# A change to a kernel

A Trainium2 kernel in Tile. Each change is traced through the code before it is run; then its result is given, and at the end why.

## The inputs

From the reference program:

~~~python
D_MODEL = 2048
BATCH = 1
SEQ = 256
DEPTH = 1
DEC_BATCH = 8
DEC_SEQ = 1
PAST_LEN = 2048
PAGE_SIZE = 128
D_MIX = D_MODEL
D_A = D_MIX // 2
D_B = D_MIX - D_A
H_A = 4
DK = D_A // H_A
DV = D_A // H_A
G_B = 8
CONV_W = 3
D_FF = 5504
CHUNK = 64
GATE_CAP = 15.0
EPS = 1e-6
D_IN_TOT = 4 * D_A + 2 * H_A + 3 * D_B
kernel_name = "hymba_mlstm_shortconv_macaron_step"
_drawn_inputs = setup_inputs
def setup_inputs(seed: int = 0) -> dict:
    key = jax.random.key(seed)
    ks = iter(jax.random.split(key, 32))
    f32 = jnp.float32
    def nrm(shape, scale):
        return jax.random.normal(next(ks), shape, f32) * scale
    def gain(shape):
        return 1.0 + nrm(shape, 0.05)
    b_in = jax.random.normal(next(ks), (DEPTH, H_A), f32) * 0.1
    b_fg = 3.0 + jax.random.normal(next(ks), (DEPTH, H_A), f32) * 0.1
    return {
        "x_prompt": nrm((BATCH, SEQ, D_MODEL), 1.0),
        "x_sample": nrm((DEC_BATCH, DEC_SEQ, D_MODEL), 1.0),
        "state_mlstm_C": nrm((DEPTH, DEC_BATCH, H_A, DK, DV), 0.1),
        "state_mlstm_n": nrm((DEPTH, DEC_BATCH, H_A, DK), 0.1),
        "state_mlstm_m": nrm((DEPTH, DEC_BATCH, H_A), 1.0),
        "state_conv": nrm((DEPTH, DEC_BATCH, CONV_W - 1, D_B), 1.0),
        "norm_ffn1": gain((DEPTH, D_MODEL)),
        "ffn1_gate": nrm((DEPTH, D_MODEL, D_FF), D_MODEL ** -0.5),
        "ffn1_up": nrm((DEPTH, D_MODEL, D_FF), D_MODEL ** -0.5),
        "ffn1_down": nrm((DEPTH, D_FF, D_MODEL), D_FF ** -0.5),
        "norm_mix": gain((DEPTH, D_MODEL)),
        "w_in": nrm((DEPTH, D_MODEL, D_IN_TOT), D_MODEL ** -0.5),
        "b_gates": jnp.concatenate([b_in, b_fg], axis=-1),
        "conv_w": nrm((DEPTH, CONV_W, D_B), CONV_W ** -0.5),
        "conv_b": nrm((DEPTH, D_B), 0.02),
        "norm_mlstm": gain((DEPTH, D_A)),
        "norm_conv": gain((DEPTH, D_B)),
        "w_out": nrm((DEPTH, D_MIX, D_MODEL), D_MIX ** -0.5),
        "norm_ffn2": gain((DEPTH, D_MODEL)),
        "ffn2_gate": nrm((DEPTH, D_MODEL, D_FF), D_MODEL ** -0.5),
        "ffn2_up": nrm((DEPTH, D_MODEL, D_FF), D_MODEL ** -0.5),
        "ffn2_down": nrm((DEPTH, D_FF, D_MODEL), D_FF ** -0.5),
        "norm_final": gain((D_MODEL,)),
    }
def setup_inputs(seed=0):
    import zlib
    import numpy as np
    out = dict(_drawn_inputs(seed))
    spreads = {}
    factors = {'conv_b': 4.82, 'norm_mlstm': 3.775, 'norm_ffn2': 3.65}
    for name, (base, spread) in spreads.items():
        noise = np.random.default_rng([zlib.crc32(name.encode()), seed]).standard_normal(out[name].shape)
        drawn = base * np.exp(spread * noise) if base else spread * noise
        out[name] = __import__('jax').numpy.asarray(drawn.astype(out[name].dtype))
    for name, factor in factors.items():
        out[name] = (out[name] * factor).astype(out[name].dtype)
    return out
~~~

## The kernel

This version passes the check below. Parts that the changes do not touch are left out, as marked.

~~~python
from contextlib import ExitStack
import concourse.bass as bass
import concourse.tile as tile
from concourse import mybir
from concourse.masks import make_identity
from concourse._compat import with_exitstack
# ... lines 7 to 12 stand in the diff
KB = D // 128
SEQ = 256
NS = 8
T = SEQ + NS
DFF = 5504
NFB = DFF // 128
HALVES = (range(0, 22), range(22, NFB))
DA = 1024
# ... lines 21 to 24 left out
WK = 8
WARM = 29
SW, SX, S3 = 2.0**14, 2.0**8, 2.0**8
SA = {"1": 2.0**9, "2": 2.0**7}
SEEN = 16
SUMS = (2.0**20, 2.0**60)
SQUARES = (2.0, 2.0**29)
NSTAT = 320
SPANS = [slice(128, T), slice(0, 128)]
# ... lines 34 to 41 stand in the diff
V_ML, V_NC, V_CB, V_CW = 64, 72, 80, 88
NV = 112
Q, K, V, O, GB, GC, XC = (8 * i for i in range(7))
def head_blocks(hd):
    return [p + 2 * hd + i for p in (Q, K, V) for i in range(2)]
def conv_blocks(cb):
    return [GC + cb, XC + cb, GB + cb]
MIX_ORDER = "h0 c0 h1 c1 c2 h2 c3 c4 h3 c5 c6 c7 o0 o1 o2 o3 o4 o5 o6 o7".split()
# ... lines 50 to 72 stand in the diff
    ffn("1", 2)
    add("gates", a["wg"], KB, 64)
    for item in MIX_ORDER:
        for b in mix_blocks(item):
            add(("in", b), a["win"][b], KB)
    half = KB // 2
    for k0 in (0, half):
        for db in range(2):
            add(("out", db), a["wout"][db][:, k0 : k0 + half], half)
    for db in range(2, KB):
        add(("out", db), a["wout"][db], KB)
    ffn("2", 0)
    return plan
def hymba_step(tc: tile.TileContext, a: dict):
    nc = tc.nc
    with tc.tile_pool(name="shared", bufs=1) as pool:
# ... lines 89 to 102 left out
def step(ctx: ExitStack, tc: tile.TileContext, a: dict, shared, bad=None):
# ... lines 104 to 106 left out
    half_size = bad is not None
    PART = F16 if half_size else F32R
    sw, sx, s3 = (SW, SX, S3) if half_size else (1.0, 1.0, 1.0)
    sa = SA if half_size else {"1": 1.0, "2": 1.0}
    AHEAD = 5 if half_size else 2
    queue = nc.gpsimd if half_size else nc.sync
    side = nc.gpsimd if half_size else nc.vector
    const = ctx.enter_context(tc.tile_pool(name="const", bufs=1))
    hpool = ctx.enter_context(tc.tile_pool(name="hpool", bufs=1))
    xpool = ctx.enter_context(tc.tile_pool(name="xpool", bufs=1))
    wpool = ctx.enter_context(tc.tile_pool(name="wpool", bufs=3))
    tmp = ctx.enter_context(tc.tile_pool(name="tmp", bufs=2))
    psum = ctx.enter_context(tc.tile_pool(name="psum", bufs=4, space=PSUM))
    vecs = const.tile([128, NV], F32, name="vecs")
    h = []
    hpair, hfour = [], []
    for kb in range(0, KB, 4):
# ... lines 124 to 140 left out
    if half_size:
        for _ in range(WARM):
            idle = psum.tile([128, 512], F32, tag="ps", name="idle", bufs=8)
            nc.tensor.matmul(idle[:, :128], ones16, ones16, start=True, stop=True)
    zeros = const.tile([128, SEQ], F32, name="zeros")
    nc.vector.memset(zeros, 0.0)
    rs, eps = {}, {}
    for n, g in ((D, 1.0 / (sw * sx)), (D, 1.0), (HD, 1.0), (128, 1.0)):
        rs[n, g] = s = (g / (2.0 * n)) ** (1.0 / 3.0)
        eps[n, g] = const.tile([128, 1], F32, name=f"eps{n}_{g}")
        nc.vector.memset(eps[n, g], EPS / (s * s))
    gains = vecs
    if half_size:
        gains = const.tile([128, V_FIN], F32, name="gains")
    if half_size:
        make_identity(nc, ident)
        nc.gpsimd.memset(beyond, 1.0)
        nc.gpsimd.affine_select(
# ... lines 159 to 165 stand in the diff
            nc.scalar.activation(dst, src, AF.Copy, scale=scale)
        else:
            nc.scalar.copy(dst, src)
    def low(dst, src, hi, scale=1.0):
        hi = hi if half_size else hi.bitcast(F32)
        if half_size or not isinstance(scale, float):
            nc.vector.scalar_tensor_tensor(
                dst, src, scale, hi, op0=ALU.mult, op1=ALU.subtract
            )
        else:
            nc.vector.tensor_tensor(dst, src, hi, op=ALU.subtract)
    def fetch():
        if not plan:
            return
        key, src, n, m, several = plan.pop(0)
# ... lines 181 to 188 stand in the diff
        lows = []
        for src, (h_, l_), cols in pairs:
            h_, l_ = h_[:, :n, cols], l_[:, :n, cols]
            src = src[:, :, : cols.stop - cols.start]
# ... lines 193 to 208 stand in the diff
    def tick(step=None):
        if step is None:
            seq[0] = int(seq[0]) + 1
        else:
            seq[0] += step
        for fn, args in agenda.pop(seq[0], []):
            fn(*args)
    def bank():
        return psum.tile([128, 512], F32, tag="ps", name="ps", bufs=8)
    def three(ps, wh, wl, xk, first, last):
        nc.tensor.matmul(ps, wh, xk[:, 0, :], start=first, stop=False)
        nc.tensor.matmul(ps, wh, xk[:, 1, :], start=False, stop=False)
        nc.tensor.matmul(ps, wl, xk[:, 0, :], start=False, stop=last)
    def product(key, x, order, m=128):
        tick()
        ps = bank()[:m, :T]
        k, half = 0, 0.5
        while k < len(order):
            while plan and len(ready) + len(held) < AHEAD:
                fetch()
            got, hi, lo, n = ready.pop(0)
            assert got == key, (got, key)
            for i in range(n):
                three(
                    ps, hi[:, i, :m], lo[:, i, :m], x[order[k]], k == 0, k == len(order) - 1
                )
# ... lines 235 to 325 stand in the diff
        for k0 in range(0, KB, WK):
            while plan and len(ready) + len(held) < AHEAD:
                fetch()
            got, hi, lo, n = ready.pop(0)
            assert got == key and n == WK, (got, key, n)
            for k in range(0, n, 4):
                for term, (w, part) in enumerate(((hi, 0), (hi, 1), (lo, 0))):
                    for c in range(4):
                        nc.tensor.matmul(
                            ps[32 * c : 32 * c + 32], w[:, k + c, :32],
                            x[k0 + k + c][:, part, :], start=(k0 + k + term == 0),
                            stop=(k0 + k + 4 == KB and term == 2), tile_position=(0, 32 * c),
                        )
            if k0 + n < KB:
                fetch()
        return ps
    def products2(keys, x, order):
        ps = [bank()[:, :T] for _ in keys]
        k = 0
        while k < len(order):
            tick()
            for j, key in enumerate(keys):
                while plan and len(ready) + len(held) < AHEAD:
                    fetch()
                got, hi, lo, n = ready.pop(0)
# ... lines 351 to 361 left out
    def products_by_span(keys, x, order, spans):
# ... lines 363 to 366 left out
        held = {key: [] for key in keys}
        for _ in range(len(ready) + len(plan)):
            if not ready:
                fetch()
            tile_ = ready.pop(0)
# ... lines 372 to 388 left out
    def products4(x, ahead):
        ps = [bank()[:, :T] for _ in range(4)]
        ahead(FIRST[0])
        fetch()
        for g, (k0, nk, j0, nj) in enumerate(FIRST):
# ... lines 394 to 399 left out
            _, hi, lo, _ = ready.pop(0)
            for n, (w, part) in enumerate(((hi, 0), (hi, 1), (lo, 0))):
                for k in range(nk):
                    for j in range(nj):
                        nc.tensor.matmul(
                            ps[j0 + j], w[:, nk * j + k, :], x[k0 + k][:, part, :],
                            start=(k0 + k + n == 0), stop=(k0 + k == KB - 1 and n == 2),
                        )
        return ps
    def t264(tag, bufs=2, p=128):
        return tmp.tile([p, T], F32, tag=tag, name=tag, bufs=bufs)
    def split(dst, src, scale):
        high(dst[:, 0, :], src, scale)
        low(dst[:, 1, :], src, dst[:, 0, :], scale)
    stat = squares = None
    stats, norms, verdicts = [], [], []
    if half_size:
        stat = const.tile([128, NSTAT], F32, name="stat")
        nc.gpsimd.memset(stat, 2.0 * SUMS[0])
# ... lines 419 to 424 stand in the diff
            stats.append(j)
            for r in rows or [slice(0, 128)]:
                nc.vector.tensor_reduce(
                    stat[r, j : j + 1], ps[r, n - SEEN : n], axis=mybir.AxisListType.X,
                    op=ALU.add, apply_absolute_value=True,
                )
    def watch_norm(ssum):
        if half_size:
            j = 2 * len(norms)
            norms.append(j)
            for i, op in enumerate((ALU.min, ALU.add)):
# ... lines 436 to 441 stand in the diff
        ok = tmp.tile([128, 3, n], F32, tag="okp", name="okp", bufs=1)
        nc.vector.scalar_tensor_tensor(
            ok[:, 0], one, PAIR_RATIO, other, op0=ALU.mult, op1=ALU.is_ge
        )
        nc.vector.scalar_tensor_tensor(
            ok[:, 1], other, PAIR_RATIO, one, op0=ALU.mult, op1=ALU.is_ge
        )
        nc.vector.memset(ok[:, 2], 1.0)
# ... lines 450 to 455 stand in the diff
        verdicts.append(all_ok)
    def judge(x, bounds):
        n = x.shape[-1]
        ok = tmp.tile([128, NSTAT], F32, tag="ok", name="ok", bufs=1)[:, :n]
        nc.vector.tensor_scalar(ok, x, bounds[0], None, op0=ALU.is_ge)
        nc.vector.scalar_tensor_tensor(
            ok, x, bounds[1], ok, op0=ALU.is_le, op1=ALU.mult
        )
        all_ok = const.tile([128, 1], F32, name=f"verdict{len(verdicts)}")
        nc.vector.tensor_reduce(all_ok, ok, axis=mybir.AxisListType.X, op=ALU.min)
        verdicts.append(all_ok)
    def rsqrt(out, ssum, n, g=1.0, later=False):
        s = rs[n, g]
        w = ssum.shape[-1]
        narrow = w <= NS
        def part(tag):
            if narrow:
                return tmp.tile([128, NS], F32, tag=tag + "8", name=tag + "8", bufs=2)
# ... lines 474 to 493 left out
        ps = bank()[:, : src[0].shape[-1]]
# ... lines 495 to 497 left out
    class Norm:
        def __init__(self, tag, col):
            self.tag, self.col, self.x, self.acc = tag, col, [None] * KB, None
            self.forms = []
        def block(self, kb):
            self.cut(kb)
            self.square(kb)
        def cut(self, kb):
            x = xpool.tile([128, 2, T], PART, tag=f"x{kb}", name=f"x{self.tag}{kb}")
            gain = gains[:, self.col + kb : self.col + kb + 1]
            if half_size and self.col == V_N1 and kb == 0:
                nc.vector.tensor_scalar(
                    x[:, 0, :], h[0], vecs[:, self.col : self.col + 1], sx, op0=ALU.mult,
                    op1=ALU.mult,
                )
                nc.vector.tensor_scalar_mul(gains, vecs[:, :V_FIN], sx)
                low(x[:, 1, :], h[0], x[:, 0, :], gain)
            else:
                split(x, h[kb], gain)
# ... lines 517 to 539 stand in the diff
            side.tensor_tensor(sq, h[kb], h[kb], op=ALU.mult)
            if new:
                self.acc = sq
            else:
                side.tensor_tensor(self.acc, self.acc, sq, op=ALU.add)
        def square_pairs(self, pool, pairs):
            for i in pairs:
                sq = pool.tile([128, 2, T], F32, tag=f"f{i}", name=f"sq{i}")
                nc.scalar.activation(sq, hpair[i], AF.Square)
                if i == 0:
                    self.acc = sq
                elif half_size and i == 4:
                    self.more = sq
                elif half_size and i == 5:
                    side.tensor_tensor(self.more, self.more, sq, op=ALU.add)
                else:
                    nc.vector.tensor_tensor(self.acc, self.acc, sq, op=ALU.add)
                if half_size and i == KB // 2 - 1:
                    nc.vector.tensor_tensor(self.acc, self.acc, self.more, op=ALU.add)
        def finish_span(self, cols, *rest):
            self.ssum = column_sums(self.acc[:, cols], *rest)
            newton = rsqrt(self.r[:, cols], self.ssum, D, later=True)
            if half_size:
                j = len(stats)
                stats.append(j)
                nc.scalar.activation(
                    t264("ta")[:, : cols.stop - cols.start], self.ssum, AF.Copy, scale=2.0**10,
# ... lines 567 to 569 left out
        def finish(self, *rest):
            self.r = t264("rstd", 1)
            if len(self.acc.shape) == 3:
                rest += (self.acc[:, 1],)
                self.acc = self.acc[:, 0]
            self.ssum = column_sums(self.acc, *rest)
            rsqrt(self.r, self.ssum, D, 1.0 / (sw * sx))
            at(2, watch_norm, self.ssum)
    def ffn(layer, norm, done, start=None, end=None):
        with ExitStack() as stack:
            apool = stack.enter_context(tc.tile_pool(name=f"act_{norm.tag}", bufs=1))
            norm.fpool = fpool = stack.enter_context(
# ... lines 582 to 619 stand in the diff
                    nc.scalar.activation(sg, z[:, 0], AF.Silu)
# ... lines 621 to 639 stand in the diff
                    if first:
                        norm.finish()
                        first = False
                    zg = t264("ta")
                    nc.vector.tensor_tensor(zg, pg, norm.r, op=ALU.mult)
                    watch(pg)
                    sg = t264("tb")
                    nc.scalar.activation(sg, zg, AF.Silu)
                    pu = gate_up(j, "u")
                    zu = t264("tc")
# ... lines 650 to 662 stand in the diff
                        for n, ps in enumerate(ps4):
                            early[n // 2, "gu"[n % 2]] = ps
                        for step, pairs in ((0, (0, 1)), (1, (2, 3)), (1.5, (4, 5)), (2, (6, 7))):
                            at(step, norm.square_pairs, fpool, pairs)
                        tick(0)
# ... lines 668 to 707 stand in the diff
        if j0 == 0:
            if k0:
                nc.sync.dma_start(
                    hpair[k0 // 2][:, k0 % 2 : k0 % 2 + n, :], a["xt"][:, k0 : k0 + n, :]
                )
            for kb in range(k0, k0 + n):
                n1.cut(kb)
# ... lines 715 to 721 stand in the diff
        bank=bank, at=at, tick=tick, queue=queue, side=side,
        beyond=beyond, half_size=half_size,
        watch=watch, high=high, low=low, PART=PART, s3=s3,
        out_scale=1.0 / (sw * s3),
    ))
    nf = Norm("f", V_FIN)
    spans = SPANS if half_size else [slice(0, T)]
    nf.r = t264("rstd", 1)
    def gained(kb, cols):
        gain = vecs[:, V_FIN + kb : V_FIN + kb + 1]
        nc.scalar.activation(h[kb][:, cols], h[kb][:, cols], AF.Copy, scale=gain)
    def done(kb):
        nf.square(kb)
        gained(kb, slice(0, T))
    def scaled(k0, n, cols, dma):
        t = hfour[k0 // 4][:, k0 % 4 : k0 % 4 + n, cols]
        r = nf.r[:, cols].unsqueeze(1).to_broadcast([128, n, cols.stop - cols.start])
        nc.vector.tensor_tensor(t, t, r, op=ALU.mult)
        dma.dma_start(a["yt"][:, k0 : k0 + n, cols], t)
    def end(keys, act, order, scale):
        sums, late = [], []
        def early_span(cols, sums):
            nf.finish_span(cols, *sums)()
            gained(KB - 1, cols)
            for k0 in range(0, KB - 4, 4):
                scaled(k0, 4, cols, nc.sync)
            late.append(cols)
        for key, cols, ps in products_by_span(keys, act, order, spans):
            db = key[-1]
            t = h[db][:, cols]
            nc.vector.scalar_tensor_tensor(t, ps, scale, t, op0=ALU.mult, op1=ALU.add)
            sq = t264("sq")[:, : cols.stop - cols.start]
            nc.vector.tensor_tensor(sq, t, t, op=ALU.mult)
            sums.append(sq)
            if cols is spans[0]:
                watch(ps)
            if db < KB - 1:
                gained(db, cols)
            elif cols is not spans[-1]:
                at(1.5, early_span, cols, sums)
                sums = []
        newton = nf.finish_span(cols, *sums)
        gained(KB - 1, cols)
        for c in late:
            scaled(KB - 4, 4, c, nc.sync)
        newton()
    early = []
    def judge_early():
        early.append(len(stats))
        judge(stat[:, : early[0]], SUMS)
        judge(squares, SQUARES)
        judge(twins.rearrange("p g n -> p (g n)"), SUMS)
        judge_pairs(twins)
    def judge_late():
        late = stat[:, early[0] : len(stats)]
        n = len(stats) - early[0]
        ok = tmp.tile([128, 2, n], F32, tag="ok", name="ok", bufs=1)
        nc.vector.tensor_scalar(ok[:, 0], late, SUMS[0], None, op0=ALU.is_ge)
        count = const.tile([128, 1], F32, name="count")
        nc.vector.scalar_tensor_tensor(
            ok[:, 1], late, SUMS[1], ok[:, 0], op0=ALU.is_le, op1=ALU.mult, accum_out=count
        )
        ps = bank()[:1, :1]
        for i, v in enumerate(verdicts):
            nc.tensor.matmul(ps, v, ones[:, :1], start=(i == 0), stop=False)
# ... lines 787 to 793 stand in the diff
    if half_size:
        counted, least = judge_late()
        scaled(4, 4, cols, nc.scalar)
        nc.vector.tensor_scalar(bad, counted, least, None, op0=ALU.is_lt)
        tc.no_sync_barrier()
        tc.mark_branch_hint_location("held", "LikelyTaken", engines=BRANCHING)
        tc.no_sync_barrier()
    else:
        scaled(4, 4, cols, nc.scalar)
    for k0, n, dma in ((8, 4, nc.sync), (12, 2, nc.scalar), (14, 2, nc.sync)):
        scaled(k0, n, cols, dma)
def mix(tc, a, nm, n2, h, e):
    nc = tc.nc
    const, tmp, psum, vecs, zeros, ones = (
        e["const"], e["tmp"], e["psum"], e["vecs"], e["zeros"], e["ones"])
    ident, bg = e["ident"], e["bg"]
    product, split, rsqrt, column_sums, t264 = (
        e["product"], e["split"], e["rsqrt"], e["column_sums"], e["t264"])
    bank, at, tick, queue, side = e["bank"], e["at"], e["tick"], e["queue"], e["side"]
    watch, high, low, PART = e["watch"], e["high"], e["low"], e["PART"]
    all_k = range(KB)
    def project(b, out=None, tag="ta"):
        ps = product(("in", b), nm.x, all_k)
        z = out if out is not None else t264(tag)
        nc.vector.tensor_tensor(z, ps, nm.r, op=ALU.mult)
# ... lines 819 to 827 left out
    mp = inner.enter_context(tc.tile_pool(name="mixp", bufs=1))
# ... lines 829 to 832 left out
    if e["half_size"]:
        rows64 = mp.tile([128, 64], F32, name="rows64")
        nc.vector.memset(rows64, 0.0)
        for g in range(2):
            nc.vector.tensor_reduce(
                rows64[:, 32 * g : 32 * g + 16],
                ident.rearrange("p (c g r) -> p g r c", c=4, g=2)[:, g],
                axis=mybir.AxisListType.X, op=ALU.add,
            )
        beside = e["product_beside"]("gates", nm.x)
        parts = t264("tb")
# ... lines 844 to 904 left out
        for sb in range(2):
# ... lines 906 to 909 left out
        for sb in range(2):
# ... lines 911 to 927 left out
        nc.scalar.activation(em, ms, AF.Exp, scale=-1.0)
# ... lines 929 to 931 left out
    for n, fn in (
        (2, gates_cap), (3, gates_log), (3, gates_series), (4, gates_rows), (5.5, gates_by_token)
    ):
        at(n, fn)
    class Head:
# ... lines 937 to 1172 left out
        def sample_update(self, n):
            rb, c = self.rb[n], self.c[n]
            for b in range(2):
                col = SEQ + 2 * n + b
# ... lines 1177 to 1190 left out
        def sample_output(self, n):
            for b in range(2):
                col = SEQ + 2 * n + b
# ... lines 1194 to 1198 left out
        def squares(self):
            self.sq = mp.tile([128, 2, NS], F32, tag="sq8", name="sq8")
            nc.scalar.activation(self.sq, ha[self.hd][:, :, SEQ:T], AF.Square)
        def norm(self):
            self.rs = mp.tile([128, NS], F32, tag="rs8", name="rs8")
            sums = column_sums(self.sq[:, 0, :], self.sq[:, 1, :])
            self.newton = rsqrt(self.rs, sums, HD, later=True)
        def scale(self):
# ... lines 1207 to 1211 left out
    class Conv:
# ... lines 1213 to 1236 left out
        def col(self, j):
# ... lines 1238 to 1254 left out
        def sums(self):
            self.rs = t264("rs")
            self.newton = rsqrt(self.rs, column_sums(self.sq), 128, later=True)
        def scale(self):
            self.newton()
            col = vecs[:, V_NC + self.cb : V_NC + self.cb + 1]
# ... lines 1261 to 1263 left out
        def high(self):
            high(x3[8 + self.cb][:, 0, :], self.y, e["s3"])
        def low(self):
            t = x3[8 + self.cb]
            low(t[:, 1, :], self.y, t[:, 0, :], e["s3"])
    class Gate:
        def __init__(self, ob):
            self.ob = ob
            self.z = project(O + ob, tag="zo" if e["half_size"] else "ta")
            steps = (1, 1.5, 2, 2) if ob == last[-1] else (1.5, 2, 2.5, 3)
# ... lines 1274 to 1292 left out
    last = [int(item[1]) for item in MIX_ORDER[n:]]
# ... lines 1294 to 1302 left out
    with tc.tile_pool(name="x3a", bufs=1, reuse_waits="tile") as x3p:
# ... lines 1304 to 1314 left out
        order = list(range(8, 16)) + list(range(8))
        for db, ps in enumerate(e["products2"]([("out", 0), ("out", 1)], x3, order)):
            result(db, ps)
        for db in range(2, KB):
# ... lines 1319 to 1328 left out
def kernel(**inputs):
# ... lines 1330 to 1346 left out
    order = list(range(8, 16)) + list(range(8))
# ... lines 1348 to 1392 left out
~~~

## The check

Each version is built for the chip and then run in the instruction-level simulator with its race detector on. The run must end, and the outputs must be finite and agree with the reference within bounds. A version can fail by a data race, a semaphore race, a deadlock, NaN or inf, wrong values, a read of memory that it has not written, or a refusal by the build. The simulator fills memory that was never written with NaN and refuses most reads of bytes that still belong to an earlier tile. Tile gives a tile its slot at its first write; tiles of one tag take their slots in the order in which the code first writes them, while other ready work may be reordered; a deadlock over slots is found when the kernel is built.

## Change 1, to the kernel above

~~~diff
--- before.py
+++ after.py
@@ -7,6 +7,7 @@
 F32 = mybir.dt.float32
 F32R = mybir.dt.float32r
 F16 = mybir.dt.float16
+BF16 = mybir.dt.bfloat16
 AF = mybir.ActivationFunctionType
 ALU = mybir.AluOpType
 D = 2048
@@ -34,8 +35,15 @@
 BRANCHING = [getattr(mybir.EngineType, e) for e in ("SP", "Activation", "PE", "DVE")]
 FIRST = [(k, 1, 0, 4) for k in range(4)]
 FIRST += [(k, 2, j, 2) for k in range(4, KB, 2) for j in (0, 2)]
-SEVEN = {n: list(range(j, 22, 3)) + list(range(22, NFB, 3)) for n, j in (("1", 10), ("2", 7))}
-PAIRS = sum(len(v) for v in SEVEN.values())
+GU_SEVEN = {
+    n: [j for half in starts for j in half]
+    for n, starts in (
+        ("1", (range(7, 22, 5), range(9, 22, 5), range(22, NFB - 1, 5), range(24, NFB - 1, 5))),
+        ("2", (range(5, 22, 5), range(7, 22, 5), range(22, NFB - 1, 5), range(24, NFB - 1, 5))),
+    )
+}
+DOWN_SEVEN = {("1", 0): (1, 3, 5, 7), ("1", 1): (1, 3, 5, 6), ("2", 0): (1, 3, 5, 7), ("2", 1): (1, 3, 4)}
+PAIRS = sum(len(v) for v in GU_SEVEN.values()) + sum(len(v) for v in DOWN_SEVEN.values())
 TH = T // 2
 PAIR_RATIO, TOKEN_RATIO = 2.0**6, 2.0**16
 V_N1, V_MIX, V_N2, V_FIN = 0, 16, 32, 48
@@ -50,23 +58,34 @@
 def mix_blocks(item):
     n = int(item[1])
     return {"h": head_blocks, "c": conv_blocks, "o": lambda ob: [O + ob]}[item[0]](n)
-def weight_plan(a, apart=None):
+def weight_plan(a, sevens):
     plan = []
     def add(key, src, n, m=128):
         parts = -(-n // WK)
         cut = [n * i // parts for i in range(parts + 1)]
         for k0, k1 in zip(cut, cut[1:]):
             plan.append((key, src[:, k0:k1, :], k1 - k0, m, 1))
+    def beside(key, one, other, n):
+        for k0 in range(0, n, WK):
+            for w in (one, other):
+                plan.append((key, w[:, k0 : min(k0 + WK, n), :], min(WK, n - k0), 128, 1))
     def ffn(layer, first):
         gu, d = a[f"w{layer}gu"], a[f"w{layer}d"]
         for half, blocks in enumerate(HALVES):
             for j in blocks:
-                if j >= first and (apart is None or j not in apart[layer]):
+                if sevens and j in GU_SEVEN[layer]:
+                    beside((layer, "gu", j), gu[j, 0], gu[j, 1], KB)
+                elif j >= first:
                     add((layer, "g", j), gu[j, 0], KB)
                     add((layer, "u", j), gu[j, 1], KB)
-            for db in range(KB):
-                b0, b1 = blocks[0], blocks[-1] + 1
-                add((layer, "d", half, db), d[db][:, b0:b1, :], b1 - b0)
+            b0, b1 = blocks[0], blocks[-1] + 1
+            for db in range(0, KB, 2):
+                one, other = (d[i][:, b0:b1, :] for i in (db, db + 1))
+                if sevens and db // 2 in DOWN_SEVEN[layer, half]:
+                    beside((layer, "dd", half, db), one, other, b1 - b0)
+                else:
+                    add((layer, "d", half, db), one, b1 - b0)
+                    add((layer, "d", half, db + 1), other, b1 - b0)
     four = a["w1gu"][0:2].rearrange("j g p k m -> p (j g) k m")
     for k0, nk, j0, nj in FIRST:
         plan.append(("four", four[:, j0 : j0 + nj, k0 : k0 + nk, :], nj * nk, 128, nj))
@@ -159,7 +178,7 @@
             beyond, beyond, pattern=[[1, SEQ]], compare_op=ALU.is_gt, fill=0.0, base=0,
             channel_multiplier=-1,
         )
-    plan = weight_plan(a, SEVEN if half_size else None)
+    plan = weight_plan(a, half_size)
     ready = []
     def high(dst, src, scale=1.0):
         if half_size or not isinstance(scale, float):
@@ -181,8 +200,8 @@
         raw = wpool.tile([128, WK, 128], F32, tag="wraw", name="wraw", bufs=AHEAD + 1)[:, :n, :m]
         dst = raw.rearrange("p (f k) m -> p f k m", f=several) if several > 1 else raw
         nc.sync.dma_start(dst, src)
-        hi = wpool.tile([128, WK, 128], PART, tag="whi", name="whi", bufs=AHEAD + 1)
-        lo = wpool.tile([128, WK, 128], PART, tag="wlo", name="wlo", bufs=AHEAD + 1)
+        parts = wpool.tile([128, 2, WK, 128], PART, tag="w", name="w", bufs=AHEAD + 1)
+        hi, lo = parts[:, 0], parts[:, 1]
         pairs = [(raw, (hi, lo), slice(0, m))]
         if half_size and key == "gates":
             pairs = [(raw[:, :, 32 * g :], (hi, lo), slice(16 * g, 16 * g + 16)) for g in (0, 1)]
@@ -193,16 +212,28 @@
             high(h_, src, sw)
             lows.append((l_, src, h_, sw))
         release()
-        held.append((lows, (key, hi, lo, n)))
+        held.append((lows, (key, hi, lo, n), parts))
         if not lag[0]:
             release()
     held, lag = [], [False]
     def release():
-        for lows, tile_ in held:
+        for lows, tile_, parts in held:
             for x in lows:
                 low(*x)
             ready.append(tile_)
+            if tile_[0][1] in ("gu", "dd"):
+                beside.append(parts)
+                if len(beside) == 2:
+                    sums.append(weight_sums(*beside, tile_[3] // 2))
+                    beside.clear()
         held.clear()
+    beside, sums, spool = [], [], [None]
+    def weight_sums(one, other, n):
+        s = spool[0].tile([128, 4, 2, WK // 2, 128], PART, tag="s", name="s", bufs=3)[:, :, :, :n]
+        a_, b_, c_, d_ = (w[:, :, i : 2 * n : 2] for w in (one, other) for i in (0, 1))
+        for out, x, y in ((0, c_, d_), (1, b_, d_), (2, s[:, 0], b_), (3, s[:, 2], a_)):
+            nc.vector.tensor_tensor(s[:, out], x, y, op=ALU.add)
+        return s
     seq, agenda = [0], {}
     def at(delta, fn, *args):
         agenda.setdefault(int(seq[0]) + delta, []).append((fn, args))
@@ -235,91 +266,91 @@
                 k += 1
             if k < len(order) or lag[0]:
                 fetch()
-            prepare_step()
             tick(half)
             half = 0
         return ps
-    steps, step_no, step_end, formed = {}, [None], [0], {}
-    def prepare(pool, layer):
-        gu = a[f"w{layer}gu"]
-        ks = [slice(0, 4), slice(4, 8)]
-        raws = [None, None]
-        steps.clear()
-        step_no[0] = None
-        def load(j, c):
-            raws[c] = raw = pool.tile([128, 4, 4, 128], F32, tag="raw", name="sraw", bufs=2)
-            for g in range(2):
-                blocks = gu[j, g].rearrange("p (s k) m -> p s k m", s=2)
-                queue.dma_start(raw[:, 2 * g : 2 * g + 2], blocks[:, :, ks[c], :])
-        def blocks(j, c):
-            if c == 0:
-                formed[j, 0] = [
-                    pool.tile([128, 3, 8, 128], PART, tag=f"sa{i}", name=f"sa{i}")
-                    for i in range(2)
-                ]
-            high(formed[j, 0][0][:, :, ks[c]], raws[c][:, 0:3], sw)
-        def blocks_low(j, c):
-            hi, lo = formed[j, 0]
-            low(lo[:, :, ks[c]], raws[c][:, 0:3], hi[:, :, ks[c]], sw)
-        sums = [None]
-        def all_sums(j, c):
-            raw = raws[c]
-            if c == 0:
-                formed[j, 1] = [
-                    pool.tile([128, 4, 8, 128], PART, tag=f"sb{i}", name=f"sb{i}")
-                    for i in range(2)
-                ]
-            sums[0] = s = pool.tile([128, 4, 4, 128], F32, tag="ssum", name="ssum")
-            nc.vector.tensor_tensor(s[:, 2], raw[:, 2], raw[:, 3], op=ALU.add)
-            nc.vector.tensor_tensor(s[:, 3], s[:, 2], raw[:, 1], op=ALU.subtract)
+    def token_sums(out, even, odd):
+        left, right = slice(0, TH), slice(TH, T)
+        for n, x, y, op in (
+            (0, odd[:, :, left], odd[:, :, right], ALU.subtract),
+            (1, even[:, :, right], odd[:, :, right], ALU.subtract),
+            (2, out[:, 0], even[:, :, right], ALU.add),
+            (3, even[:, :, left], out[:, 2], ALU.subtract),
+        ):
+            side.tensor_tensor(out[:, n], x, y, op=op)
+    def product_pair(key, x, forms, order):
+        tick()
+        one, other, more = bank(), bank(), bank()
+        left, right = slice(0, TH), slice(TH, T)
+        spare = slice(T, T + TH)
+        count, k0 = len(order), 0
+        def correct(ps, w, x, first, last):
+            nc.tensor.matmul(ps, w[0], x[:, 1], start=first, stop=False)
+            nc.tensor.matmul(ps, w[1], x[:, 0], start=False, stop=last)
+        while k0 < count:
+            tiles = []
+            for _ in range(2):
+                while plan and len(ready) + len(held) < AHEAD or not ready:
+                    fetch()
+                tiles.append(ready.pop(0))
+                assert tiles[-1][0] == key, (tiles[-1][0], key)
+            (_, hi0, lo0, n), (_, hi1, lo1, _) = tiles
+            s = sums.pop(0)
+            xs = [x[order[k0 + i]] for i in range(n)]
+            last = k0 + n == count
+            for ps, hi, lo in ((one, hi0, lo0), (other, hi1, lo1)):
+                for i in range(n):
+                    nc.tensor.matmul(
+                        ps[:, :T], hi[:, i], xs[i][:, 0], start=(k0 + i == 0), stop=False
+                    )
+                if n % 2:
+                    correct(ps[:, :T], (hi[:, n - 1], lo[:, n - 1]), xs[n - 1], False, False)
+            fetch()
+            if last or k0 == 0:
+                tick(0.5)
+            for f in range(7):
+                for i in range(n // 2):
+                    first = k0 + i == 0
+                    end = last and i == n // 2 - 1 and f in (2, 5, 6)
+                    e, o = 2 * i, 2 * i + 1
+                    t = forms[k0 // 2 + i]
+                    a_, b_, c_ = (hi0[:, e], lo0[:, e]), (hi0[:, o], lo0[:, o]), (hi1[:, e], lo1[:, e])
+                    w = (a_, b_, c_, *((s[:, f, 0, i], s[:, f, 1, i]) for f in range(4)))[f]
+                    ps, rhs, own = (
+                        (one[:, left], xs[e][:, :, left], False),
+                        (one[:, spare], xs[o][:, :, left], False),
+                        (other[:, left], t[:, 3], False),
+                        (more[:, TH : 2 * TH], t[:, 0], True),
+                        (more[:, 2 * TH : 3 * TH], t[:, 1], False),
+                        (more[:, left], t[:, 2], False),
+                        (one[:, right], xs[e][:, :, right], False),
+                    )[f]
+                    correct(ps, w, rhs, first and own, end)
+            k0 += n
+            if k0 < count:
+                fetch()
+            if k0 == n:
+                tick()
+        return one, other, more
+    def join(banks):
+        one, other, more = banks
+        y = tmp.tile([128, 5, TH], F32, tag="y5", name="y5", bufs=1)
+        p = more[:, : 3 * TH].rearrange("p (n t) -> p n t", n=3)
+        z = y[:, 0:4].rearrange("p (g s) t -> p g (s t)", g=2)
+        nc.scalar.copy(y[:, 0], one[:, T : T + TH])
+        def rest():
+            nc.vector.tensor_tensor(y[:, 4], y[:, 0], p[:, 0], op=ALU.subtract)
             nc.vector.tensor_tensor(
-                s[:, 0:2], raw[:, 0:4:2],
-                s[:, 3].unsqueeze(1).to_broadcast([128, 2, 4, 128]), op=ALU.subtract,
-            )
-            high(formed[j, 1][0][:, :, ks[c]], s, sw)
-        def sums_low(j, c):
-            hi, lo = formed[j, 1]
-            low(lo[:, :, ks[c]], sums[0], hi[:, :, ks[c]], sw)
-        for n, j in enumerate(SEVEN[layer]):
-            for s, fn, c in (
-                (2, blocks, 0), (3, blocks_low, 0), (3, blocks, 1), (4, blocks_low, 1),
-                (5, all_sums, 0), (6, sums_low, 0), (7, all_sums, 1), (8, sums_low, 1),
-            ):
-                steps.setdefault(8 * n + s - (3 if n == 0 else 0), []).append((fn, j, c))
-            for c in range(2):
-                s = -4 if n == 0 else 8 * n + (-2, -1)[c]
-                steps.setdefault(s, []).append((load, j, c))
-    def prepare_step():
-        if step_no[0] is not None and step_no[0] < step_end[0]:
-            for fn, j, c in steps.get(step_no[0], ()):
-                fn(j, c)
-            step_no[0] += 1
-    def chunk_by_seven(j, c, x, forms, banks):
-        tick()
-        hi, lo = formed.pop((j, c))
-        p, q, r = banks
-        left, right = slice(0, TH), slice(TH, T)
-        def form(n):
-            return lambda k: forms[k][:, :, n]
-        work = (
-            (p, 1, lambda k: x[k][:, :, left]), (p, 0, lambda k: x[k + 8][:, :, left]),
-            (r, 0, form(3)),
-        )
-        if c == 1:
-            work = (
-                (q, 0, lambda k: x[k][:, :, right]), (q, 2, form(1)), (q, 1, form(0)),
-                (p, 2, form(2)),
-            )
-        for f, (ps, col, b) in enumerate(work):
-            out = ps[:, col * TH : (col + 1) * TH]
-            for k in range(8):
-                for term, (w, part) in enumerate(((hi, 0), (hi, 1), (lo, 0))):
-                    nc.tensor.matmul(
-                        out, w[:, f, k, :], b(k)[:, part, :], start=(k + term == 0),
-                        stop=(k == 7 and term == 2),
-                    )
-            if f == 1:
-                tick(0.5)
+                y[:, 1:3], p[:, 1:3], y[:, 4].unsqueeze(1).to_broadcast([128, 2, TH]), op=ALU.add
+            )
+            nc.vector.tensor_tensor(y[:, 3], p[:, 1], y[:, 2], op=ALU.add)
+            nc.vector.tensor_tensor(z[:, 0], one[:, :T], z[:, 0], op=ALU.add)
+            nc.vector.tensor_tensor(z[:, 1], other[:, :T], z[:, 1], op=ALU.subtract)
+            nc.vector.tensor_reduce(
+                twins[:, :, next(twin)], y[:, 1:4:2, TH - SEEN :],
+                axis=mybir.AxisListType.X, op=ALU.add, apply_absolute_value=True,
+            )
+        return z, rest
     def product_beside(key, x):
         tick()
         ps = bank()[:, :T]
@@ -419,6 +450,9 @@
         squares = const.tile([128, 6], F32, name="squares")
         twins = const.tile([128, 2, PAIRS], F32, name="twins")
         twin = iter(range(PAIRS))
+        downs = const.tile([128, 2, 4], F32, name="downs")
+        onesb = const.tile([128, 128], BF16, name="onesb")
+        nc.gpsimd.memset(onesb, 1.0)
     def watch(ps, rows=None):
         if half_size:
             j, n = len(stats), ps.shape[-1]
@@ -436,6 +470,18 @@
                 nc.vector.tensor_reduce(
                     squares[:, j + i : j + i + 1], ssum, axis=mybir.AxisListType.X, op=op
                 )
+    def watch_tokens(z, j):
+        sq = tmp.tile([128, 2, T], BF16, tag="tokens", name="tokens", bufs=1)
+        nc.scalar.activation(sq, z, AF.Square)
+        def rest():
+            ps = bank()[:, :T]
+            for g in range(2):
+                nc.tensor.matmul(ps, onesb, sq[:, g], start=(g == 0), stop=(g == 1))
+            for i, op in enumerate((ALU.min, ALU.add)):
+                nc.vector.tensor_reduce(
+                    downs[:, i, j : j + 1], ps, axis=mybir.AxisListType.X, op=op
+                )
+        at(2, rest)
     def judge_pairs(pairs):
         one, other = pairs[:, 0], pairs[:, 1]
         n = one.shape[-1]
@@ -450,6 +496,9 @@
         nc.vector.scalar_tensor_tensor(
             ok[:, 2, :3], squares[:, 0::2], TOKEN_RATIO, squares[:, 1::2], op0=ALU.mult,
             op1=ALU.is_ge,
+        )
+        nc.vector.scalar_tensor_tensor(
+            ok[:, 2, 3:7], downs[:, 0], TOKEN_RATIO, downs[:, 1], op0=ALU.mult, op1=ALU.is_ge
         )
         all_ok = const.tile([128, 1], F32, name=f"verdict{len(verdicts)}")
         nc.vector.tensor_reduce(all_ok, ok, axis=mybir.AxisListType.XY, op=ALU.min)
@@ -517,23 +566,9 @@
             self.x[kb] = x
             return x
         def form(self, k):
-            b = tmp.tile([128, 7, TH], F32, tag="y7", name="form_b", bufs=1)
-            t = tmp.tile([128, 4, TH], F32, tag="form_t", name="form_t", bufs=2)
-            for i, kb in enumerate((k + 8, k)):
-                nc.scalar.activation(
-                    b[:, 2 * i : 2 * i + 2].rearrange("p s t -> p (s t)"), h[kb], AF.Copy,
-                    scale=gains[:, self.col + kb : self.col + kb + 1],
-                )
-            side.tensor_tensor(t[:, 0:2], b[:, 1:4:2], b[:, 0:2], op=ALU.subtract)
-            side.tensor_tensor(t[:, 2], b[:, 3], t[:, 0], op=ALU.subtract)
-            side.tensor_tensor(t[:, 3], t[:, 2], b[:, 2], op=ALU.subtract)
-            self.parts = t
-        def form_split(self, k):
-            t = self.parts
-            x = self.fpool.tile([128, 2, 4, TH], PART, tag=f"f{k}", name=f"f{k}")
-            high(x[:, 0], t)
-            self.forms.append(x)
-            at(0.5 if seq[0] == int(seq[0]) else 1, low, x[:, 1], t, x[:, 0])
+            t = self.fpool.tile([128, 4, 2, TH], PART, tag=f"f{k}", name=f"f{k}")
+            token_sums(t, self.x[2 * k], self.x[2 * k + 1])
+            self.forms.append(t)
         def square(self, kb):
             new = self.acc is None
             sq = t264("acc", 1) if new else t264("sq")
@@ -582,38 +617,32 @@
                 tc.tile_pool(name=f"forms_{norm.tag}", bufs=1)
             )
             early = {}
-            sevens = SEVEN[layer] if half_size else []
+            sevens = GU_SEVEN[layer] if half_size else []
             def gate_up(j, which):
                 return early.pop((j, which), None) or product((layer, which, j), norm.x, range(KB))
             first = True
-            seven = {}
             def activated(j, i, zu, sg):
                 nc.vector.tensor_tensor(zu, zu, sg, op=ALU.mult)
-                act[j] = t = apool.tile([128, 2, T], PART, tag=f"a{i}", name=f"a{i}")
+                if i % 2 == 0:
+                    couple[0] = apool.tile([128, 2, 2, T], PART, tag=f"a{i}", name=f"a{i}")
+                act[j] = t = couple[0][:, i % 2]
                 high(t[:, 0, :], zu, sa[layer])
                 rest = t[:, 1, :], zu, t[:, 0, :], sa[layer]
                 if lag[0] and j < blocks[-1] - 2:
                     at(1.5, low, *rest)
                 else:
                     low(*rest)
+                if half_size and i % 2:
+                    at(2, act_form, i // 2, couple[0])
+            couple, act_forms = [None], {}
+            def act_form(n, pair):
+                act_forms[n] = t = spool[0].tile([128, 4, 2, TH], PART, tag=f"g{n}", name=f"g{n}")
+                token_sums(t, pair[:, 0], pair[:, 1])
             def by_seven(j, i):
-                p, q, r = (b[:, : 3 * TH].rearrange("p (n t) -> p n t", n=3) for b in seven[j])
-                m1 = tmp.tile([128, TH], F32, tag="m1", name="m1", bufs=1)
-                nc.scalar.copy(m1, p[:, 0])
-                y = tmp.tile([128, 7, TH], F32, tag="y7", name="y7", bufs=1)
-                z = y[:, 0:4].rearrange("p (g s) t -> p g (s t)", g=2)
+                z, rest = join(product_pair((layer, "gu", j), norm.x, norm.forms, range(KB)))
                 sg = t264("tb")
-                def twice(v):
-                    return v.unsqueeze(1).to_broadcast([128, 2, TH])
                 def halves():
-                    nc.vector.tensor_tensor(y[:, 0:5:4], p[:, 1:3], twice(m1), op=ALU.add)
-                    nc.vector.tensor_tensor(y[:, 5:7], q[:, 1:3], twice(y[:, 4]), op=ALU.add)
-                    nc.vector.tensor_tensor(y[:, 1:4:2], q[:, 0:2], y[:, 5:7], op=ALU.add)
-                    nc.vector.tensor_tensor(y[:, 2], y[:, 6], r[:, 0], op=ALU.subtract)
-                    nc.vector.tensor_reduce(
-                        twins[:, :, next(twin)], y[:, 1:4:2, TH - SEEN :],
-                        axis=mybir.AxisListType.X, op=ALU.add, apply_absolute_value=True,
-                    )
+                    rest()
                     nc.vector.tensor_tensor(
                         z, z, norm.r.unsqueeze(1).to_broadcast([128, 2, T]), op=ALU.mult
                     )
@@ -621,19 +650,9 @@
                 at(1, halves)
                 at(2, activated, j, i, z[:, 1], sg)
             if half_size:
-                spool = stack.enter_context(tc.tile_pool(name=f"seven_{norm.tag}", bufs=1))
-                prepare(spool, layer)
+                spool[0] = stack.enter_context(tc.tile_pool(name=f"seven_{norm.tag}", bufs=1))
             for half, blocks in enumerate(HALVES):
                 act = {}
-                step_end[0] = 8 * len(sevens) + 8
-                order = []
-                for i, j in enumerate(blocks):
-                    if j in sevens:
-                        order += [("seven", i, j, 0)]
-                    elif j - 2 in sevens:
-                        order += [("seven", i - 2, j - 2, 1), ("one", i, j, 0)]
-                    else:
-                        order += [("one", i, j, 0)]
                 def block(i, j):
                     nonlocal first
                     pg = gate_up(j, "g")
@@ -650,13 +669,9 @@
                     nc.vector.tensor_tensor(zu, pu, norm.r, op=ALU.mult)
                     activated(j, i, zu, sg)
                     watch(pu)
-                for kind, i, j, c in order:
-                    if kind == "seven":
-                        if c == 0:
-                            seven[j] = [bank() for _ in range(3)]
-                        chunk_by_seven(j, c, norm.x, norm.forms, seven[j])
-                        if c == 1:
-                            by_seven(j, i)
+                for i, j in enumerate(blocks):
+                    if j in sevens:
+                        by_seven(j, i)
                         continue
                     if first and start is not None:
                         ps4 = start()
@@ -668,40 +683,44 @@
                         for which in "gu":
                             early[2, which] = product((layer, which, 2), norm.x, range(KB))
                     if half_size and j == (3 if start is not None else 1):
-                        room = 2 * (sevens[0] - j) - 2
-                        for k in range(9):
-                            when = 1 + int(k * room / 8 * 2) / 2
-                            if k:
-                                at(when, norm.form_split, k - 1)
-                            if k < 8:
-                                at(when, norm.form, k)
-                        for fn, *what in steps.pop(-4):
-                            at(2, fn, *what)
-                    if half_size and j == sevens[0] - 3:
-                        step_no[0] = -4
-                    if half_size and half == 0 and j == blocks[-1]:
-                        step_end[0] = step_no[0]
+                        for k in range(8):
+                            at(1 + k / 2, norm.form, k)
                     lag[0] = half_size and j >= (3 if start is not None else 1)
                     if (j, "g") in early and not first:
                         at(j / 2 + 1, block, i, j)
                         continue
                     block(i, j)
                 apart = 2 if half == 1 and end is not None else 0
-                if half == 0 and half_size:
-                    step_end[0] += 4
-                for db in range(KB - apart):
-                    ps = product((layer, "d", half, db), act, list(blocks))
+                scale = 0.5 / (sw * sa[layer])
+                def joined(half, db, z, rest):
+                    rest()
                     nc.vector.scalar_tensor_tensor(
-                        h[db], ps, 0.5 / (sw * sa[layer]), h[db], op0=ALU.mult, op1=ALU.add
+                        hpair[db // 2], z, scale, hpair[db // 2], op0=ALU.mult, op1=ALU.add
                     )
                     if half == 1:
                         done(db)
-                    watch(ps)
+                        done(db + 1)
+                    if db // 2 == DOWN_SEVEN[layer, half][0]:
+                        watch_tokens(z, 2 * (layer == "2") + half)
+                for db in range(0, KB - apart, 2):
+                    if half_size and db // 2 in DOWN_SEVEN[layer, half]:
+                        forms = [act_forms[n] for n in range(len(blocks) // 2)]
+                        ps = product_pair((layer, "dd", half, db), act, forms, list(blocks))
+                        at(1, joined, half, db, *join(ps))
+                        continue
+                    for i in (db, db + 1):
+                        ps = product((layer, "d", half, i), act, list(blocks))
+                        nc.vector.scalar_tensor_tensor(
+                            h[i], ps, scale, h[i], op0=ALU.mult, op1=ALU.add
+                        )
+                        if half == 1:
+                            done(i)
+                        watch(ps)
                 lag[0] = False
                 release()
                 if apart:
                     keys = [(layer, "d", half, db) for db in range(KB - apart, KB)]
-                    end(keys, act, list(blocks), 0.5 / (sw * sa[layer]))
+                    end(keys, act, list(blocks), scale)
     n1 = Norm("1", V_N1)
     def ahead(part):
         k0, n, j0, _ = part
@@ -715,7 +734,6 @@
     nm = Norm("m", V_MIX)
     ffn("1", n1, nm.block, lambda: products4(n1.x, ahead))
     n2 = Norm("2", V_N2)
-    step_no[0] = None
     mix(tc, a, nm, n2, h, dict(
         const=const, tmp=tmp, psum=psum, ident=ident, ones=ones, zeros=zeros, vecs=vecs, bg=bg,
         product=product, product_beside=product_beside, products2=products2, split=split, rsqrt=rsqrt, column_sums=column_sums, t264=t264,
@@ -787,7 +805,7 @@
         nc.tensor.matmul(ps, count, ones[:, :1], start=False, stop=True)
         return ps, 128.0 * (len(verdicts) + n) - 0.5
     if half_size:
-        at(2 * NFB + 2 * KB - 8, judge_early)
+        at(2 * NFB + 2 * KB - 4, judge_early)
     ffn("2", n2, done, end=end)
     cols = spans[-1]
     scaled(0, 4, cols, nc.sync)
~~~

### Trace

1. The diff by hunk:
 - `BF16` added.
 - `SEVEN` becomes `GU_SEVEN` and `DOWN_SEVEN`, with a new `PAIRS`.
 - `weight_plan` interleaves two blocks under keys "gu" and "dd".
 - `fetch` makes one tile, tag "w", in place of "whi" and "wlo".
 - `release` adds `weight_sums`, tag "s", bufs 3.
 - `prepare` and `chunk_by_seven` are replaced by `token_sums`, `product_pair` (three banks) and `join` (tag "y5").
 - `downs`, `onesb`, `watch_tokens` and a wider `judge_pairs` are added.
 - `form` reads `self.x`.
 - `activated` pairs act tiles, and `act_form` uses tags g0..g10.
 - The down loop goes by pairs, and `judge_early` moves to +114.

2. Constants. `GU_SEVEN["1"]` is 7, 12, 17, 9, 14, 19 and 22, 27, 32, 37, 24, 29, 34, 39: 14 entries. Layer 2 has 4+3+8 = 15. `DOWN_SEVEN` has 4+4+4+3 = 15. `PAIRS` is 44, and each pair calls `next(twin)` once, so the iterator is used up exactly and every twin column is written.

3. Plan against use. For 16 k blocks `beside` cuts 8, 8; for 22 it cuts 8, 8, 6; for 21 it cuts 8, 8, 5. Both tiles of a cut are adjacent, and `product_pair` pops two per turn. Blocks 14 and 15 of ("2", 1) keep "d" keys, as `end` asks. Keys "four" and "gates" have second characters "o" and "a", so neither enters `beside`.

4. Algebra. Let a, b be `one`'s even and odd weights, c, d the other's, and E, O the even and odd inputs. Then t0 = O_L-O_R, t1 = E_R-O_R, t2 = t0+E_R, t3 = E_L-t2. The weight sums are c+d, b+d, b+c+d, a+b+c+d.
 - First block left: aE_L + bO_L.
 - First block right: (a+b+c+d)E_R + (c+d)t0 + bO_L - (b+c+d)t2 = aE_R + bO_R.
 - Second block left: c·t3 - [(b+d)t1 + bO_L - (b+c+d)t2] = cE_L + dO_L.
 - Second block right: -y3 = cE_R + dO_R.
 `correct` is bilinear in the (hi, lo) pairs, so the identity holds for the corrections, while hi·hi is added directly over all T columns. Rounding in an fp16 sum touches only terms already smaller by about 2^-11.

5. The odd cut, n=5: `weight_sums(..., 2)` slices 0, 2 and 1, 3. Forms 8 and 9 are used, and `if n % 2` corrects input 20 directly on `one` and `other`. Form 10, left from half 0, is not read.

6. PSUM bits. Does a start flag wipe a neighbour? In `one`, the first matmul starts on `[:, :T]`; the spare columns 264..395 first arrive with start False on cleared bits, so they overwrite. `more` starts at f=3 on 132..263, then f=4 and f=5 write cleared columns. 396 fp32 fit in a 512-column bank. The left part of `one` gets no stop flag; the Trainium skill (PSUM page) says that flag has no observable effect on hardware.

7. fp16 range. Weights are about 360 times a normal, and four summed stay under 10^4. Layer 2 inputs carry a gain near 3.65 and 2^8; an estimated extreme is near 9000, and four at once would still be below 65504. Layer 2 activations are scaled 2^7, with an estimated extreme near 20000 and neighbours much smaller. No overflow is expected.

8. Ticks. `product` advances one integer and a half. `product_pair` does s+1, s+1.5, s+2 (when `k0 == n`), then s+2.5 on the last cut. Three cuts give the same, so no half key is skipped.

9. `judge_early` at +114. Gate and up take 86 ticks, half 0 downs 16. In half 1 the pair db=8 takes 111 and 112, its `joined` runs at 113, and 114 is the tick of db=11. The last twin is written at 113. The last `downs` column comes from db=2: `joined` at 107, `rest` at 109. All are written before the reads. `ok[:, 2, 3:7]` fits in 44 columns.

10. `y5` has one buffer. Can a second `join` precede the readers of the first? j=7: `halves` and `activated` run at block 8's two ticks, before j=9 joins. Pairs 3 and 4 of ("2", 1) are adjacent: `joined` runs at the next `tick()`, before that pair's `join`. Pair 7 followed by j=22 behaves the same way. `watch_tokens` issues its Square inside `joined`.

11. Couples. Is the even member always activated first? j=20 in layer 2 is activated at the u tick of block 21, before block 21 calls `activated`. Deferred blocks 1 and 2 run at +1.5 and +2, ahead of block 3's call. No two gate/up sevens are adjacent. Delayed `low` uses 1.5 and `act_form` uses 2. The last form of half 0 runs at db=1's tick, and db=2 collects the list afterwards.

12. `norm.form` starts at j=3 (layer 1) or j=1 (layer 2) and ends at +4.5, that is within two blocks; the first pair is j=7 or j=5. It reads x tiles whose two parts `split` wrote.

13. Weight slots. From 5 waiting: pop 4, fetch 5, pop 4, mid fetch 5, plus two in use: 7 tiles over 6 slots, with the correction matmuls still to be written in the code. Does the seventh make a cycle? Its `high` waits for the oldest tile's matmuls. Those need only lows and sums issued before the pop, plus earlier forms; none needs the seventh tile. It costs time, with no cycle. For "s", with 6 tiles waiting, the mid fetch completes the third pair's sum: three live, three buffers. A fourth is written only after the current reads.

14. `spool[0]` is set before layer 1's j=7 and layer 2's j=5 weights can be fetched, at most six tiles ahead. Layer 1's last pair is consumed before its pool closes.

15. Space. Removed from the seven pool: 16384+12288+16384+8192 = 53248 B. Added: 3·8192 + 11·2112 = 47808 B. `tmp` also shrinks, by 8448 against 3948 B. Act tiles keep their bytes.

16. Operands. GpSimd `token_sums` touches SBUF only. Each vector op in `join` and `joined` has at most one PSUM tensor. `onesb` and `sq` are both bf16, and the matmul goes to fp32 PSUM. A false token verdict would only select the full-precision branch. That branch takes single products and never calls `act_form`. Uses of removed names in unprinted lines cannot be seen.

17. Weighing. No fault was found. The riskiest new access is the mid-group fetch over six "w" slots, closed by `tiles.append(ready.pop(0))` taking tiles whose lows and sums are already issued. Next is the shared bank of `one`, closed by `own` being False. The forecast is a pass, with some doubt over the slot scheduling and the missing stop flags.

Verdict before the run: it passes the check (chance of passing: 77 in 100).

### Result

The version passed the check. It also gave the right result on a Trainium2 chip.

## Why change 1 passed

A near version read memory that it had not written, or went out of bounds:

~~~text
RuntimeError: Attempt to read data for sbuf tensor twins_175 (id: 26) accessed memory that's partially uninitialized
~~~

From that version to this one:

~~~diff
--- before.py
+++ after.py
@@ -806,5 +806,5 @@
         return ps, 128.0 * (len(verdicts) + n) - 0.5
     if half_size:
-        at(2 * NFB + 2 * KB - 5, judge_early)
+        at(2 * NFB + 2 * KB - 4, judge_early)
     ffn("2", n2, done, end=end)
     cols = spans[-1]
~~~

The easiest place to break was the tick at which `judge_early` reads `twins`. Each `product` advances one integer tick, and `product_pair` two. In layer 2, gate and up take 86 ticks and half 0's downs 16, so half 1's downs start at tick 103. `DOWN_SEVEN["2", 1]` is `(1, 3, 4)`, so the last pair is db=8, at ticks 111 and 112. `at(1, joined, half, db, *join(ps))` defers its `rest()`, which writes the last column through `twins[:, :, next(twin)]`, to tick 113.

`at(2 * NFB + 2 * KB - 4, judge_early)` is 86 + 32 - 4 = 114, one tick later, at db=11. All 44 columns are then written.

The near version used `- 5`, tick 113. `at` appends to a list, and `judge_early` was registered before `ffn("2", ...)`, so it ran ahead of `joined` in the same tick. It read 43 written columns and one unwritten, which fits the message "twins_175 ... partially uninitialized". The cause is the code's own order of emission.

The products stay right because hi times hi is added directly, and in the corrections the four token sums and four weight sums cancel to the plain correction products. In each bank only the first matmul has the start flag, so the columns first written later find cleared bits and overwrite, as the Trainium skill (PSUM page) states.

The trace in hindsight. The forecast was right. Step 9 decided it: it put the last twin at tick 113 and the judge at 114, exactly the margin the near version lost. It did not mention that the judge would come first within a shared tick. Step 2's 44 columns recount correctly (14 + 15 + 15). Step 12 is wrong in one detail: in layer 1 `cut` writes x tile 0 by `tensor_scalar` and `low`, not by `split`; both parts are still written, so its conclusion holds. Step 7's ranges are estimates, and step 16 leaves uses in unprinted lines open. The result settles the doubts over the build, meaning space and the seventh tile over six "w" slots, and over values, both in the simulator and in the chip run. The missing stop flags did no harm in either run.

To carry over. When deferred work is re-timed by pairing products, recount the tick of the last write to each statistics column against the tick of the judge that reads it, and for an equal tick check which was registered first.
